# A change to a kernel

A Trainium2 kernel in Tile. Each change is traced through the code before it is run; then its result is given, and at the end why.

## The inputs

From the reference program:

~~~python
D_MODEL = 1024
BATCH = 1
SEQ = 512
DEPTH = 1
DEC_BATCH = 1
DEC_SEQ = 256
PAST_LEN = 128
RWKV_HEADS = 8
RWKV_HEAD_DIM = 64
RWKV_WIDTH = RWKV_HEADS * RWKV_HEAD_DIM
DECAY_LORA = 64
ICLR_LORA = 64
GATE_LORA = 128
RET_HEADS = 4
RET_HEAD_DIM = 128
RET_WIDTH = RET_HEADS * RET_HEAD_DIM
RET_CHUNK = 128
ROPE_BASE = 10000.0
D_FF = 2816
RWKV_COLS = 3 * RWKV_WIDTH + DECAY_LORA + ICLR_LORA + GATE_LORA
RET_COLS = 4 * RET_WIDTH
IN_COLS = RWKV_COLS + RET_COLS + 2 * D_MODEL
ALPHA = (2.0 * DEPTH) ** 0.25
BETA = (8.0 * DEPTH) ** -0.25
LN_EPS = 1e-5
RWKV_GN_EPS = 64e-5
RET_GN_EPS = 1e-6
F32 = jnp.float32
kernel_name = 'hybrid_rwkv7_retention_macaron_encoder'
_first_inputs = setup_inputs
_narrow_inputs = setup_inputs
~~~

The reference program's inputs, by name, type and shape:

~~~text
x_prompt: float32 [1, 512, 1024]
x_sample: float32 [1, 256, 1024]
ffn1_up: float32 [1, 1024, 5632]
ffn1_down: float32 [1, 2816, 1024]
ln1_g: float32 [1, 1024]
ln1_b: float32 [1, 1024]
w_in: float32 [1, 1024, 5888]
shift_prev: float32 [1, 1792]
shift_next: float32 [1, 1792]
rwkv_w0: float32 [1, 2, 512]
rwkv_w2: float32 [1, 2, 64, 512]
rwkv_a0: float32 [1, 2, 512]
rwkv_a2: float32 [1, 2, 64, 512]
rwkv_g2: float32 [1, 128, 512]
rwkv_k_k: float32 [1, 512]
rwkv_k_a: float32 [1, 512]
rwkv_r_k: float32 [1, 8, 64]
rwkv_lnx_g: float32 [1, 512]
rwkv_lnx_b: float32 [1, 512]
w_branch_a: float32 [1, 512, 1024]
w_branch_b: float32 [1, 512, 1024]
w_out: float32 [1, 1024, 1024]
ln2_g: float32 [1, 1024]
ln2_b: float32 [1, 1024]
ffn2_up: float32 [1, 1024, 5632]
ffn2_down: float32 [1, 2816, 1024]
ln3_g: float32 [1, 1024]
ln3_b: float32 [1, 1024]
~~~

## The kernel

This version passes the check below.

~~~python
from contextlib import ExitStack
import numpy as np
import concourse.bass as bass
import concourse.tile as tile
from concourse import mybir
F32 = mybir.dt.float32
F32R = mybir.dt.float32r
BF16 = mybir.dt.bfloat16
AF = mybir.ActivationFunctionType
ALU = mybir.AluOpType
AX = mybir.AxisListType
PSUM = bass.MemoryType.PSUM
DRAM = bass.MemoryType.DRAM
P = 128
D = 1024
KT = D // P
TP, TS = 512, 256
T = TP + TS
SEGS = ((0, TP), (TP, T))
FF = 2816
NF = FF // P
W = 512
NFT = W // P
NH = 64
C = 64
NC = T // C
RH = 4
ALPHA = 2.0 ** 0.25
LN_EPS = 1e-5
KAPPA = float(np.exp(-0.5))
RET_OFF = 384
RET_W = RET_OFF + TP
V_LN = {1: 0, 2: 16, 3: 32}
V_SP, V_SN, V_W0, V_A0 = 48, 62, 76, 84
V_KK, V_KA, V_RK, V_LG, V_LB = 92, 96, 100, 104, 108
NV = 112
class Builder:
    def __init__(self, ctx, tc, I, O, dbg=None):
        self.tc, self.nc, self.I, self.O, self.dbg = tc, tc.nc, I, O, dbg or {}
        self.const = ctx.enter_context(tc.tile_pool(name="const", bufs=1))
        self.wp = ctx.enter_context(tc.tile_pool(name="wp", bufs=2))
        self.xp = ctx.enter_context(tc.tile_pool(name="xp", bufs=8))
        self.ps2 = ctx.enter_context(tc.tile_pool(name="ps2", bufs=2, space=PSUM))
        self.ps1 = ctx.enter_context(tc.tile_pool(name="ps1", bufs=4, space=PSUM))
        self.dram = ctx.enter_context(tc.tile_pool(name="dr", bufs=1, space=DRAM))
        self.bp = None
        self.n = 0
    def nm(self, s):
        self.n += 1
        return f"{s}{self.n}"
    def pool(self, ctx, name, bufs):
        return ctx.enter_context(self.tc.tile_pool(name=self.nm(name), bufs=bufs))
    def b3(self, s, pool=None):
        return (pool or self.bp).tile([P, T], F32, tag="b3", name=self.nm(s))
    def mmps(self):
        return self.ps2.tile([P, T], F32, tag="mm", name=self.nm("mm"))
    def bank(self):
        return self.ps1.tile([P, 512], F32, tag="bk", name=self.nm("bk"))
    def small(self, w, x):
        out = []
        for a, b in SEGS:
            ps = self.bank()[:, :b - a]
            self.nc.tensor.matmul(ps, w, x[:, a:b], start=True, stop=True)
            out.append((a, b, ps))
        return out
    def dump(self, key, ap, dst=None):
        if key in self.dbg:
            self.nc.sync.dma_start(self.dbg[key] if dst is None else dst(self.dbg[key]), ap)
    def load(self, name, shape, pool=None):
        t = (pool or self.const).tile(shape, F32, name=self.nm(name))
        self.nc.sync.dma_start(t, self.I[name])
        return t
    def consts(self):
        nc = self.nc
        self.vec = vec = self.load("vec", [P, NV])
        self.eps = self.const.tile([P, 4], F32, name="eps")
        for i, v in enumerate((4 * LN_EPS, LN_EPS, 64e-5, 1e-6)):
            nc.vector.memset(self.eps[:, i:i + 1], v)
        self.ones = self.const.tile([P, P], F32, name="ones")
        nc.vector.memset(self.ones, 1.0 / D)
        self.onesd = self.const.tile([P, P], F32, name="onesd")
        nc.vector.memset(self.onesd, 1.0 / P)
        self.ident = self.load("ident", [P, P])
        self.bones = self.load("bones", [P, P])
        self.bmean = self.const.tile([P, P], F32, name="bmean")
        nc.scalar.mul(self.bmean, self.bones, 1.0 / NH)
        self.mask = self.load("mask", [P, 1, 2, C])
        self.flip = self.load("flip", [C, C])
        self.vm = self.const.tile([P, 14], F32, name="vm")
        nc.vector.tensor_tensor(out=self.vm, in0=vec[:, V_SP:V_SP + 14], in1=vec[:, V_SN:V_SN + 14], op=ALU.add)
        nc.vector.tensor_scalar(self.vm, self.vm, -1.0, 1.0, ALU.mult, ALU.add)
        self.ka1 = self.const.tile([P, 4], F32, name="ka1")
        nc.vector.tensor_scalar(self.ka1, vec[:, V_KA:V_KA + 4], -1.0, 1.0, ALU.mult, ALU.add)
        self.ka2 = self.const.tile([P, 4], F32, name="ka2")
        nc.vector.tensor_scalar(self.ka2, self.ka1, 2.0, None, ALU.mult)
    def vcol(self, i):
        return self.vec[:, i:i + 1]
    def wtile(self, src, dims):
        nc = self.nc
        n = dims[0] * dims[1]
        raw = self.wp.tile([P, D], F32, tag="wr", name=self.nm("wr"))[:, :n]
        hi = self.wp.tile([P, D], F32R, tag="wh", name=self.nm("wh"))[:, :n]
        lo = self.wp.tile([P, D], F32R, tag="wl", name=self.nm("wl"))[:, :n]
        nc.sync.dma_start(raw.rearrange("p (a b) -> p a b", b=dims[1]), src)
        nc.scalar.copy(hi, raw)
        nc.vector.tensor_tensor(out=lo, in0=raw, in1=hi.bitcast(F32), op=ALU.subtract)
        return tuple(t.rearrange("p (a b) -> p a b", b=dims[1]) for t in (hi, lo))
    def split(self, src, hi, lo):
        self.nc.scalar.copy(hi, src)
        self.nc.vector.tensor_tensor(out=lo, in0=src, in1=hi.bitcast(F32), op=ALU.subtract)
    def mm3(self, ps, wt, xs, segs=SEGS):
        wh, wl = wt
        n = len(xs)
        for k, (xh, xl) in enumerate(xs):
            for i, (w, x) in enumerate(((wh, xh), (wh, xl), (wl, xh))):
                for a, b in segs:
                    self.nc.tensor.matmul(ps[:, a:b], w[:, k], x[:, a:b], start=(k == 0 and i == 0),
                                          stop=(k == n - 1 and i == 2))
    def mmf(self, ps, w, x, segs=SEGS):
        for a, b in segs:
            self.nc.tensor.matmul(ps[:, a:b], w, x[:, a:b], start=True, stop=True)
    def proj(self, i):
        ps = self.mmps()
        self.mm3(ps, self.wtile(self.I["w_in"][i], (KT, P)), self.xs)
        return ps
    def xpair(self):
        h = self.xp.tile([P, T], F32R, tag="xh", name=self.nm("xh"))
        l = self.xp.tile([P, T], F32R, tag="xl", name=self.nm("xl"))
        return h, l
    def rsqrt(self, p, eps, o, t):
        nc = self.nc
        nc.scalar.activation(o, p, AF.Ln, bias=eps)
        nc.scalar.activation(o, o, AF.Exp, scale=-0.5)
        nc.vector.tensor_tensor(out=t, in0=o, in1=o, op=ALU.mult)
        nc.vector.scalar_tensor_tensor(out=t, in0=p, scalar=eps, in1=t, op0=ALU.add, op1=ALU.mult)
        nc.vector.scalar_tensor_tensor(out=o, in0=t, scalar=3.0, in1=o, op0=ALU.subtract, op1=ALU.mult)
    def layer_norm(self, pool, z, idx, eps_i, xs, seg, out=None):
        nc = self.nc
        g0 = V_LN[idx]
        a, b = seg
        n = b - a
        t2 = lambda s: pool.tile([P, TP], F32, tag="ln" + s, name=self.nm("ln"))[:, :n]
        acc, rs, tmp = t2("a"), t2("r"), t2("t")
        nc.vector.tensor_tensor(out=acc, in0=z[0][:, a:b], in1=z[1][:, a:b], op=ALU.add)
        for k in range(2, KT):
            nc.vector.tensor_tensor(out=acc, in0=acc, in1=z[k][:, a:b], op=ALU.add)
        mean = self.bank()[:, :n]
        nc.tensor.matmul(mean, self.ones, acc, start=True, stop=True)
        acc2 = t2("a")
        for k in range(KT):
            nc.vector.tensor_tensor(out=z[k][:, a:b], in0=z[k][:, a:b], in1=mean, op=ALU.subtract)
            dst = t2("s") if k else acc2
            nc.scalar.activation(dst, z[k][:, a:b], AF.Square)
            if k:
                nc.vector.tensor_tensor(out=acc2, in0=acc2, in1=dst, op=ALU.add)
        var = self.bank()[:, :n]
        nc.tensor.matmul(var, self.ones, acc2, start=True, stop=True)
        self.rsqrt(var, self.eps[:, eps_i:eps_i + 1], rs, tmp)
        for k in range(KT):
            zk = z[k][:, a:b]
            nc.vector.scalar_tensor_tensor(out=zk, in0=zk, scalar=-0.5, in1=rs, op0=ALU.mult, op1=ALU.mult)
            nc.scalar.activation(zk, zk, AF.Identity, bias=self.vcol(g0 + 8 + k), scale=self.vcol(g0 + k))
            if xs is not None:
                self.split(zk, xs[k][0][:, a:b], xs[k][1][:, a:b])
            if out is not None:
                nc.sync.dma_start(out[:, k, a:b], zk)
    def ffn(self, z, xs, up, down, after):
        nc = self.nc
        chunks, j = [], 0
        for n in (8, 7, 7):
            chunks.append(list(range(j, j + n)))
            j += n
        with ExitStack() as ctx:
            hp = self.pool(ctx, "hp", 9)
            hs = {}
            def do_up(j):
                pg = self.mmps()
                self.mm3(pg, self.wtile(up[j, :, 0], (KT, P)), xs)
                s = self.b3("s")
                nc.scalar.activation(s, pg, AF.Silu)
                pu = self.mmps()
                self.mm3(pu, self.wtile(up[j, :, 1], (KT, P)), xs)
                nc.vector.tensor_tensor(out=s, in0=s, in1=pu, op=ALU.mult)
                h = hp.tile([P, T], F32R, tag="hh", name=self.nm("hh"))
                l = hp.tile([P, T], F32R, tag="hl", name=self.nm("hl"))
                self.split(s, h, l)
                hs[j] = (h, l)
            def do_down(ci, segs=SEGS):
                ch = chunks[ci]
                a, b = segs[0][0], segs[-1][1]
                for n in range(KT):
                    ps = self.mmps()
                    self.mm3(ps, self.wtile(down[n, :, ch[0]:ch[-1] + 1], (len(ch), P)), [hs[j] for j in ch], segs)
                    if ci == 0:
                        nc.vector.scalar_tensor_tensor(out=z[n], in0=z[n], scalar=2.0 * ALPHA, in1=ps,
                                                       op0=ALU.mult, op1=ALU.add)
                    else:
                        nc.vector.tensor_tensor(out=z[n][:, a:b], in0=z[n][:, a:b], in1=ps[:, a:b], op=ALU.add)
            for ci, ch in enumerate(chunks):
                for q, j in enumerate(ch):
                    do_up(j)
                    if q == 0 and ci:
                        do_down(ci - 1)
            for seg in SEGS:
                do_down(len(chunks) - 1, (seg,))
                after(seg)
    def rope(self, ps, hi, lo):
        nc = self.nc
        sw, t = self.b3("sw", self.rb), self.b3("rt", self.rb)
        nc.scalar.copy(sw[0:NH], ps[NH:P])
        nc.scalar.copy(sw[NH:P], ps[0:NH])
        for a, b in SEGS:
            nc.vector.tensor_tensor(out=t[:, a:b], in0=ps[:, a:b], in1=self.cos[:, :b - a], op=ALU.mult)
            nc.vector.tensor_tensor(out=sw[:, a:b], in0=sw[:, a:b], in1=self.sin[:, :b - a], op=ALU.mult)
        nc.vector.tensor_tensor(out=t, in0=t, in1=sw, op=ALU.add)
        self.split(t, hi, lo)
    def ret_pools(self, ctx):
        rp = self.rp = self.pool(ctx, "rp", 1)
        self.rb = self.pool(ctx, "rb", 3)
        self.cos = self.load("cos", [P, TP], rp)
        self.sin = self.load("sin", [P, TP], rp)
    def ret_values(self, hp):
        nc, I, rp = self.nc, self.I, self.rp
        vh = rp.tile([P, 6, 256], F32R, tag="vh", name=self.nm("vh"))
        vl = rp.tile([P, 6, 256], F32R, tag="vl", name=self.nm("vl"))
        pv = [self.mmps(), self.mmps()]
        ws = []
        for kh in range(2):
            i = 22 + 2 * hp
            src = I["w_in"][i:i + 2, :, 4 * kh:4 * kh + 4].rearrange("w p k c -> p w k c")
            raw = self.wp.tile([P, 2, 4, P], F32, tag="wr", name=self.nm("wr"))
            wh = self.wp.tile([P, 2, 4, P], F32R, tag="wh", name=self.nm("wh"))
            wl = self.wp.tile([P, 2, 4, P], F32R, tag="wl", name=self.nm("wl"))
            for w in range(2):
                nc.sync.dma_start(raw[:, w], src[:, w])
            self.split(raw, wh, wl)
            ws.append((wh, wl))
        for tt in range(6):
            dst = pv[tt // 3][:, (tt % 3) * 256:(tt % 3) * 256 + 256]
            ts = slice(tt * P, tt * P + P)
            for k in range(KT):
                xh, xl = self.xs[k]
                wh, wl = ws[k // 4]
                for q, (x, w) in enumerate(((xh, wh), (xh, wl), (xl, wh))):
                    nc.tensor.matmul(dst, x[:, ts], w[:, :, k % 4], start=(k == 0 and q == 0),
                                     stop=(k == KT - 1 and q == 2))
        for g in range(2):
            v = self.b3("v", self.rb)
            nc.scalar.copy(v, pv[g])
            mu = rp.tile([P, 6, 1], F32, tag="mu", name=self.nm("mu"))
            v3 = v.rearrange("p (a e) -> p a e", e=P)
            nc.vector.tensor_reduce(out=mu, in_=v3, op=ALU.add, axis=AX.X)
            nc.vector.tensor_scalar(mu, mu, 1.0 / P, None, ALU.mult)
            nc.vector.tensor_tensor(out=v3, in0=v3, in1=mu.to_broadcast([P, 6, P]), op=ALU.subtract)
            sl = slice(3 * g, 3 * g + 3)
            self.split(v.rearrange("p (a e) -> p a e", e=256), vh[:, sl], vl[:, sl])
        self.rv = (vh, vl)
    def ret_head(self, h, yd):
        nc, I, rp = self.nc, self.I, self.rp
        hc = slice(h % 2 * P, h % 2 * P + P)
        vh, vl = (t[:, :, hc] for t in self.rv)
        qk = []
        for part in range(2):
            hi = rp.tile([P, T], F32R, tag=f"qh{part}", name=self.nm("qh"))
            lo = rp.tile([P, T], F32R, tag=f"ql{part}", name=self.nm("ql"))
            self.rope(self.proj(14 + 4 * part + h), hi, lo)
            qk.append((hi, lo))
        (qh, ql), (kh, kl) = qk
        G = rp.tile([P, RET_W], F32, tag="G", name=self.nm("G"))
        nc.sync.dma_start(G, I["ret"][h])
        op = self.mmps()
        o = [op[:, :TP], op[:, TP:T]]
        for (a, b), od in zip(SEGS, o):
            n = b - a
            nj = n // P
            for j in range(nj):
                sc = self.bank()[:, :n]
                js = slice(a + j * P, a + j * P + P)
                for q, (k, x) in enumerate(((kh, qh), (kh, ql), (kl, qh))):
                    nc.tensor.matmul(sc, k[:, js], x[:, a:b], start=(q == 0), stop=(q == 2))
                s = rp.tile([P, TP], F32, tag="s", name=self.nm("s"))[:, :n]
                g0 = RET_OFF - j * P
                nc.vector.tensor_tensor(out=s, in0=sc, in1=G[:, g0:g0 + n], op=ALU.mult)
                sh = rp.tile([P, TP], F32R, tag="sh", name=self.nm("sh"))[:, :n]
                sl = rp.tile([P, TP], F32R, tag="sl", name=self.nm("sl"))[:, :n]
                self.split(s, sh, sl)
                tt = a // P + j
                for q, (v, x) in enumerate(((vh, sh), (vh, sl), (vl, sh))):
                    nc.tensor.matmul(od, v[:, tt], x, start=(j == 0 and q == 0), stop=(j == nj - 1 and q == 2))
        rs, sq = self.b3("ors", self.rb), self.b3("osq", self.rb)
        nc.scalar.activation(sq, op, AF.Square)
        for a, b, var in self.small(self.onesd, sq):
            self.rsqrt(var, self.eps[:, 3:4], rs[:, a:b], sq[:, a:b])
        nc.vector.scalar_tensor_tensor(out=rs, in0=op, scalar=-0.5, in1=rs, op0=ALU.mult, op1=ALU.mult)
        gs = self.b3("gs", self.rb)
        nc.scalar.activation(gs, self.proj(26 + h), AF.Silu)
        nc.vector.tensor_tensor(out=rs, in0=rs, in1=gs, op=ALU.mult)
        nc.sync.dma_start(yd[h], rs)
        self.dump("yb", rs, lambda d: d[:, h])
    def shift(self, i):
        nc = self.nc
        ps = self.proj(i)
        o = self.b3("u")
        nc.scalar.activation(o, ps, AF.Copy, scale=self.vm[:, i:i + 1])
        for a, b in SEGS:
            nc.vector.scalar_tensor_tensor(out=o[:, a + 1:b], in0=ps[:, a:b - 1], scalar=self.vcol(V_SP + i),
                                           in1=o[:, a + 1:b], op0=ALU.mult, op1=ALU.add)
            nc.vector.scalar_tensor_tensor(out=o[:, a:b - 1], in0=ps[:, a + 1:b], scalar=self.vcol(V_SN + i),
                                           in1=o[:, a:b - 1], op0=ALU.mult, op1=ALU.add)
        return o
    def prep(self):
        nc = self.nc
        dt = lambda n, w: self.dram.tile([n, P, w], F32, name=self.nm("dd"))
        self.ard, self.kbd, self.vrd, self.ydd = dt(8, 2 * T), dt(8, 2 * T), dt(8, T), dt(8, T)
        self.bvd, self.ggd = dt(4, T), dt(4, T)
        self.pcs = self.const.tile([P, 2 * NFT, NC, 1], F32, name="pcs")
        with ExitStack() as ctx:
            pp = self.pp = self.pool(ctx, "pp", 1)
            self.bp = self.pool(ctx, "b3", 15)
            lo = self.load("lora", [P, 2, W], pp)
            g2 = self.load("g2", [P, W], pp)
            self.reset = pp.tile([P, NC, C], BF16, name="reset")
            nc.vector.memset(self.reset, 1.0)
            nc.vector.memset(self.reset[:, :, 0:1], 0.0)
            lt = pp.tile([P, T], F32, name="lt")
            u = self.shift(12)
            nc.scalar.activation(lt[0:64], u[0:64], AF.Tanh)
            nc.scalar.copy(lt[64:P], u[64:P])
            sg = self.shift(13)
            nc.scalar.activation(sg, sg, AF.Sigmoid)
            for f in range(NFT):
                g = self.b3("g")
                for a, b, ps in self.small(g2[:, f * P:f * P + P], sg):
                    nc.scalar.copy(g[:, a:b], ps)
                nc.sync.dma_start(self.ggd[f], g)
            for f in range(NFT):
                self.prep_f(f, lt, lo[:, :, f * P:f * P + P])
    def prep_f(self, f, lt, lo):
        nc, pp = self.nc, self.pp
        ch = lambda t: t.rearrange("p (c t) -> p c t", t=C)
        k = self.shift(4 + f)
        kk, t, m = self.b3("kk"), self.b3("t"), self.b3("m")
        nc.scalar.activation(kk, k, AF.Copy, scale=self.vcol(V_KK + f))
        nc.scalar.activation(t, kk, AF.Square)
        for a, b, ss in self.small(self.bones, t):
            nc.vector.tensor_scalar(m[:, a:b], ss, 1e-24, 65536.0, ALU.max, ALU.mult)
        nc.scalar.activation(t, m, AF.Ln)
        nc.scalar.activation(t, t, AF.Exp, scale=-0.5)
        nc.vector.tensor_tensor(out=m, in0=m, in1=t, op=ALU.mult)
        nc.vector.tensor_tensor(out=m, in0=m, in1=t, op=ALU.mult)
        nc.vector.scalar_tensor_tensor(out=t, in0=m, scalar=3.0, in1=t, op0=ALU.subtract, op1=ALU.mult)
        nc.vector.scalar_tensor_tensor(out=kk, in0=kk, scalar=-128.0, in1=t, op0=ALU.mult, op1=ALU.mult)
        r = self.shift(f)
        aa = []
        for d in range(2):
            u = 2 * f + d
            rev = (lambda t: t[:, ::-1]) if d else (lambda t: t)
            e2, e1, c = self.b3("e2"), self.b3("e1"), self.b3("c")
            for p, q, zw in self.small(lo[0:64, d], lt[0:64]):
                nc.scalar.activation(e1[:, p:q], zw, AF.Sigmoid, bias=self.vcol(V_W0 + 4 * d + f))
            a = self.b3("a")
            for p, q, za in self.small(lo[64:P, d], lt[64:P]):
                nc.scalar.activation(a[:, p:q], za, AF.Sigmoid, bias=self.vcol(V_A0 + 4 * d + f))
            nc.vector.tensor_tensor_scan(c, self.reset.rearrange("p c t -> p (c t)"), rev(e1), 0.0, ALU.mult, ALU.add)
            nc.scalar.activation(e1, c, AF.Exp, scale=-KAPPA)
            nc.scalar.activation(e2, c, AF.Exp, scale=KAPPA)
            aa.append(a)
            ar = pp.tile([P, NC, 2, C], F32, tag="ar", name=self.nm("ar"))
            kb = pp.tile([P, NC, 2, C], F32, tag="kb", name=self.nm("kb"))
            e1c, e2c, kkc = ch(e1), ch(e2), ch(rev(kk))
            nc.scalar.copy(self.pcs[:, u], e1c[:, :, C - 1:C])
            nc.scalar.copy(ar[:, :, 1, 0:1], kkc[:, :, 0:1])
            nc.vector.tensor_tensor(out=ar[:, :, 1, 1:C], in0=kkc[:, :, 1:C], in1=e1c[:, :, 0:C - 1], op=ALU.mult)
            nc.vector.tensor_tensor(out=ar[:, :, 0], in0=ch(rev(r)), in1=e1c, op=ALU.mult)
            kt, bt, ac = kb[:, :, 0], kb[:, :, 1], ch(rev(a))
            nc.scalar.activation(kt, ac, AF.Identity, bias=self.ka1[:, f:f + 1], scale=self.vcol(V_KA + f))
            nc.vector.tensor_tensor(out=kt, in0=kt, in1=ch(rev(k)), op=ALU.mult)
            nc.vector.tensor_tensor(out=kt, in0=kt, in1=e2c, op=ALU.mult)
            nc.vector.tensor_tensor(out=bt, in0=ac, in1=kkc, op=ALU.mult)
            nc.vector.scalar_tensor_tensor(out=bt, in0=bt, scalar=-1.0, in1=e2c, op0=ALU.mult, op1=ALU.mult)
            nc.sync.dma_start(self.ard[u], ar.rearrange("p c a t -> p (c a t)"))
            nc.sync.dma_start(self.kbd[u], kb.rearrange("p c a t -> p (c a t)"))
        v = self.shift(8 + f)
        vc = self.b3("vc")
        for a, b, vmean in self.small(self.bmean, v):
            nc.vector.tensor_tensor(out=vc[:, a:b], in0=v[:, a:b], in1=vmean, op=ALU.subtract)
        nc.sync.dma_start(self.vrd[2 * f], vc)
        vr = self.b3("vr")
        nc.scalar.copy(vr, vc[:, ::-1])
        nc.sync.dma_start(self.vrd[2 * f + 1], vr)
        q = aa[0]
        nc.vector.tensor_tensor(out=q, in0=q, in1=aa[1], op=ALU.add)
        nc.scalar.activation(q, q, AF.Identity, bias=self.ka2[:, f:f + 1], scale=self.vcol(V_KA + f))
        nc.vector.tensor_tensor(out=q, in0=q, in1=k, op=ALU.mult)
        nc.vector.scalar_tensor_tensor(out=q, in0=q, scalar=self.vcol(V_RK + f), in1=r, op0=ALU.mult, op1=ALU.mult)
        for a, b, bon in self.small(self.bones, q):
            nc.vector.tensor_tensor(out=v[:, a:b], in0=v[:, a:b], in1=bon, op=ALU.mult)
        nc.sync.dma_start(self.bvd[f], v)
    def gates(self, i0, i1, gd):
        for i in range(i0, i1):
            t = self.b3("gt", self.rb)
            self.nc.scalar.activation(t, self.proj(30 + i), AF.Sigmoid)
            self.nc.sync.dma_start(gd[i], t)
    def scan(self, yb, gd):
        nc = self.nc
        with ExitStack() as ctx:
            self.sp = sp = self.pool(ctx, "sp", 2)
            self.sbd = {}
            for d in range(2):
                for q in range(2):
                    t = sp.tile([P, P], F32, name=self.nm("sbd"), bufs=1)
                    nc.gpsimd.memset(t, 0.0)
                    self.sbd[d, q] = t
            for u in range(2 * NFT):
                self.unit(u)
                if u % 4 == 0:
                    self.ret_values(u // 4)
                if u % 2 == 0:
                    self.ret_head(u // 2, yb)
                else:
                    i = u // 2 * 4
                    self.gates(i, i + 4, gd)
    def unit(self, u):
        nc, sp = self.nc, self.sp
        d = u % 2
        flat = lambda t: t.rearrange("p a t -> p (a t)")
        ar = sp.tile([P, NC, 2, C], F32, tag="ar", name=self.nm("ar"))
        kb = sp.tile([P, NC, 2, C], F32, tag="kb", name=self.nm("kb"), bufs=1)
        vr = sp.tile([P, T], F32, tag="vr", name=self.nm("vr"), bufs=1)
        nc.sync.dma_start(kb.rearrange("p c a t -> p (c a t)"), self.kbd[u])
        nc.sync.dma_start(ar.rearrange("p c a t -> p (c a t)"), self.ard[u])
        nc.sync.dma_start(vr, self.vrd[u])
        sc = sp.tile([P, NC, 2, 3, C], F32, tag="sc", name=self.nm("sc"))
        vu = sp.tile([P, NC, 2, C], F32, tag="vu", name=self.nm("vu"))
        for g in range(3):
            cs = slice(4 * g, 4 * g + 4)
            pb = [self.bank().rearrange("p (c a s) -> p c a s", a=2, s=C) for _ in range(2)]
            for i in range(4):
                c = 4 * g + i
                for h in range(2):
                    hs = slice(64 * h, 64 * h + 64)
                    nc.tensor.matmul(flat(pb[h][:, i]), flat(kb[hs, c]), flat(ar[hs, c]), start=True, stop=True)
            for h in range(2):
                nc.vector.tensor_tensor(out=sc[:, cs, h, 0:3:2], in0=pb[h], in1=self.mask.to_broadcast([P, 4, 2, C]),
                                        op=ALU.mult)
        x = self.invert_load(sc)
        for g in range(3):
            cs = slice(4 * g, 4 * g + 4)
            pt = self.bank().rearrange("p (c h s) -> p c h s", h=2, s=C)
            for i in range(4):
                nc.tensor.transpose(flat(pt[:, i]), flat(kb[:, 4 * g + i]), self.ident)
            nc.scalar.copy(sc[:, cs, :, 1], pt)
            pt = self.bank().rearrange("p (c s) -> p c s", s=P)
            for i in range(2):
                c0 = (4 * g + 2 * i) * C
                nc.tensor.transpose(pt[:, i], vr[:, c0:c0 + P], self.ident)
            for e in range(2):
                nc.scalar.copy(vu[0:64, 4 * g + e:4 * g + 4:2].rearrange("p c h t -> p c (h t)"),
                               pt[64 * e:64 * e + 64, 0:2])
            pw = self.bank().rearrange("p (c h s) -> p c h s", h=2, s=C)
            for i in range(4):
                c = 4 * g + i
                for h in range(2):
                    nc.tensor.matmul(pw[64:P, i, h], sc[0:64, c, h, 2], vu[0:64, c, h], start=True, stop=True)
            nc.scalar.copy(vu[64:P, cs], pw[64:P])
        self.invert(sc, x)
        for i in range(8):
            for q in range(2):
                c0, n = ((4, 8), (0, 4))[q] if d else ((0, 8), (8, 4))[q]
                if i < n:
                    self.step(d, q, i, c0 + i, i == n - 1, ar, sc, vu, self.pcs[:, u])
        yt = sp.tile([P, T], F32, tag="yt", name=self.nm("yt"), bufs=1)
        for a, b in SEGS:
            py = self.bank()[:, :b - a]
            for c in range(a // C, b // C):
                cd = NC - 1 - c if d else c
                nc.tensor.transpose(py[:, c * C - a:c * C + C - a], flat(ar[0:64, cd]),
                                    self.flip if d else self.ident[0:64, 0:64])
            nc.scalar.copy(yt[:, a:b], py)
        nc.sync.dma_start(self.ydd[u], yt)
    def invert_load(self, sc):
        nc, sp = self.nc, self.sp
        d1 = self.dram.tile([2, 24, 32, 32], F32, name=self.nm("d1"))
        x = sp.tile([48, 32, 32], F32, tag="x", name=self.nm("x"), bufs=1)
        blk = [sc[64 + 32 * i:96 + 32 * i, :, :, 2, 32 * i:32 * i + 32].rearrange("p c h t -> p (c h) t")
               for i in range(2)]
        for i in range(2):
            nc.sync.dma_start(d1[i].rearrange("b r c -> r b c"), blk[i])
        nc.sync.dma_start(x, d1.rearrange("i b r c -> (i b) r c"))
        return x, blk
    def invert(self, sc, xb):
        nc, sp = self.nc, self.sp
        x, blk = xb
        d2 = self.dram.tile([2, 24, 32, 32], F32, name=self.nm("d2"))
        tm = sp.tile([48, 240], F32, tag="xt", name=self.nm("xt"), bufs=1)
        for t in range(30, 0, -1):
            n = 31 - t
            tv = tm[:, :t * n].rearrange("p (a b) -> p a b", b=n)
            nc.vector.tensor_tensor(out=tv, in0=x[:, 0:t, t:t + 1].to_broadcast([48, t, n]),
                                    in1=x[:, t:t + 1, t + 1:].to_broadcast([48, t, n]), op=ALU.mult)
            nc.vector.tensor_tensor(out=x[:, 0:t, t + 1:], in0=x[:, 0:t, t + 1:], in1=tv, op=ALU.add)
        nc.vector.memset(x.rearrange("p a b -> p (a b)")[:, ::33], 1.0)
        nc.sync.dma_start(d2.rearrange("i b r c -> (i b) r c"), x)
        for i in range(2):
            nc.sync.dma_start(blk[i], d2[i].rearrange("b r c -> r b c"))
        xt = sp.tile([P, 24, 32], F32, tag="xtr", name=self.nm("xtr"), bufs=1)
        sc2 = sc.rearrange("p c h a t -> p (c h) a t")[:, :, 2]
        nc.vector.transpose(out=xt[64:96], in_=sc2[64:96, :, 0:32])
        for lo, hi in ((0, 16), (16, 24)):
            pq = self.bank().rearrange("p (b s) -> p b s", s=32)
            for b in range(lo, hi):
                nc.tensor.matmul(pq[96:P, b - lo], sc2[64:96, b, 32:64], xt[64:96, b], start=True, stop=True)
            nc.vector.tensor_copy(xt[96:P, lo:hi], pq[96:P, :hi - lo])
            pq = self.bank().rearrange("p (b s) -> p b s", s=32)
            for b in range(lo, hi):
                nc.tensor.matmul(pq[64:96, b - lo], xt[96:P, b], sc2[96:P, b, 32:64], start=True, stop=True)
            nc.vector.tensor_copy(sc2[64:96, lo:hi, 32:64], pq[64:96, :hi - lo])
    def step(self, d, s, i, c, last, ar, sc, vu, pc):
        nc, sp = self.nc, self.sp
        flat = lambda t: t.rearrange("p a t -> p (a t)")
        y = flat(ar[0:64, c])
        S = self.sbd[d, s]
        st = self.bank()
        pw, pu, ps = st[:, 0:128], st[64:P, 128:256], st[:, 256:384]
        w = vu[64:P, c]
        if i:
            nc.tensor.matmul(pw, flat(ar[:, c]), S, start=True, stop=True)
            wt = sp.tile([P, 2, C], F32, tag=f"wt{s}", name=self.nm("wt"), bufs=1)
            nc.vector.tensor_tensor(out=flat(wt[64:P]), in0=pw[64:P], in1=flat(w), op=ALU.add)
            nc.scalar.copy(y, pw[0:64])
            w = wt[64:P]
            sd = sp.tile([P, P], F32, tag=f"sd{s}", name=self.nm("sd"), bufs=1)
            nc.scalar.activation(sd, S, AF.Copy, scale=pc[:, c])
        for h in range(2):
            nc.tensor.matmul(pu[:, 64 * h:64 * h + 64], sc[64:P, c, h, 2], w[:, h], start=True, stop=True)
        nc.vector.tensor_copy(flat(vu[64:P, c]), pu)
        for h in range(2):
            nc.tensor.matmul(ps[:, 64 * h:64 * h + 64], flat(sc[:, c, h, 0:2]), vu[:, c, h], start=True, stop=True)
        if not last:
            for h in range(2):
                hs = slice(64 * h, 64 * h + 64)
                if i:
                    nc.vector.scalar_tensor_tensor(out=S[hs, hs], in0=ps[64:P, hs], scalar=pc[hs, c],
                                                   in1=sd[hs, hs], op0=ALU.mult, op1=ALU.add)
                else:
                    nc.vector.tensor_scalar(S[hs, hs], ps[64:P, hs], pc[hs, c], None, ALU.mult)
        if i:
            nc.vector.tensor_tensor(out=y, in0=ps[0:64], in1=y, op=ALU.add)
        else:
            nc.scalar.copy(y, ps[0:64])
    def branch(self, raws, pool):
        out = []
        for raw in raws:
            h = pool.tile([P, T], F32R, tag="yh", name=self.nm("yh"))
            l = pool.tile([P, T], F32R, tag="yl", name=self.nm("yl"))
            self.split(raw, h, l)
            out.append((h, l))
        return out
    def load_b3(self, src):
        t = self.b3("ld")
        self.nc.sync.dma_start(t, src)
        return t
    def finish(self, f):
        nc = self.nc
        y, y1 = self.load_b3(self.ydd[2 * f]), self.load_b3(self.ydd[2 * f + 1])
        bv, g = self.load_b3(self.bvd[f]), self.load_b3(self.ggd[f])
        nc.vector.tensor_tensor(out=y, in0=y, in1=y1, op=ALU.add)
        sq, rs = y1, self.b3("yrs")
        nc.scalar.activation(sq, y, AF.Square)
        for a, b, var in self.small(self.bmean, sq):
            self.rsqrt(var, self.eps[:, 2:3], rs[:, a:b], sq[:, a:b])
        nc.vector.scalar_tensor_tensor(out=y, in0=y, scalar=-0.5, in1=rs, op0=ALU.mult, op1=ALU.mult)
        nc.scalar.activation(y, y, AF.Identity, bias=self.vcol(V_LB + f), scale=self.vcol(V_LG + f))
        nc.vector.tensor_tensor(out=y, in0=y, in1=bv, op=ALU.add)
        nc.vector.tensor_tensor(out=y, in0=y, in1=g, op=ALU.mult)
        self.dump("ya", y, lambda dd: dd[:, f])
        return y
    def merge(self, zp, yb, gd):
        nc, I = self.nc, self.I
        with ExitStack() as ctx0:
            mp = self.pool(ctx0, "mp", 8)
            ms = []
            with ExitStack() as ctx:
                self.bp = self.pool(ctx, "b3", 11)
                yp = self.pool(ctx, "yp", 4)
                m = [self.b3("m", zp) for _ in range(KT)]
                for part, (w, g0) in enumerate((("w_b", KT), ("w_a", 0))):
                    if part:
                        ys = self.branch((self.finish(f) for f in range(NFT)), yp)
                    else:
                        ys = self.branch((self.load_b3(yb[h]) for h in range(RH)), yp)
                    for n in range(KT):
                        s = self.load_b3(gd[g0 + n])
                        ps = self.mmps()
                        self.mm3(ps, self.wtile(I[w][n], (4, P)), ys)
                        if part:
                            nc.vector.tensor_tensor(out=s, in0=s, in1=ps, op=ALU.mult)
                            nc.vector.tensor_tensor(out=m[n], in0=m[n], in1=s, op=ALU.add)
                            h = mp.tile([P, T], F32R, tag="mh", name=self.nm("mh"))
                            l = mp.tile([P, T], F32R, tag="ml", name=self.nm("ml"))
                            self.split(m[n], h, l)
                            ms.append((h, l))
                            self.dump("mix", m[n], lambda d: d[:, n])
                        else:
                            nc.vector.tensor_tensor(out=m[n], in0=s, in1=ps, op=ALU.mult)
            lp = self.pool(ctx0, "lp", 2)
            z = [self.b3("z", zp) for _ in range(KT)]
            for n in range(KT):
                h, l = self.xs[n]
                nc.scalar.mul(z[n], h.bitcast(F32), ALPHA)
                nc.vector.scalar_tensor_tensor(out=z[n], in0=l.bitcast(F32), scalar=ALPHA, in1=z[n], op0=ALU.mult, op1=ALU.add)
            self.xs = [self.xpair() for _ in range(KT)]
            for seg in SEGS:
                a, b = seg
                for n in range(KT):
                    ps = self.mmps()
                    self.mm3(ps, self.wtile(I["w_out"][n], (KT, P)), ms, (seg,))
                    nc.vector.tensor_tensor(out=z[n][:, a:b], in0=z[n][:, a:b], in1=ps[:, a:b], op=ALU.add)
                self.layer_norm(lp, z, 2, 1, self.xs, seg)
        return z
    def build(self, stages=9):
        nc, I, O = self.nc, self.I, self.O
        yb = self.dram.tile([4, P, T], F32, name="ybd")
        gd = self.dram.tile([2 * KT, P, T], F32, name="gd")
        with ExitStack() as ctx:
            zp = self.pool(ctx, "zp", 8)
            self.bp = self.pool(ctx, "b3", 3)
            lp = self.pool(ctx, "lp", 2)
            z = [self.b3("z", zp) for _ in range(KT)]
            xs = [self.xpair() for _ in range(KT)]
            for a, b in SEGS:
                for k in range(KT):
                    nc.sync.dma_start(z[k][:, a:b], I["xT"][:, k, a:b])
                    self.split(z[k][:, a:b], xs[k][0][:, a:b], xs[k][1][:, a:b])
            self.consts()
            def after(seg):
                if seg[0] == 0:
                    self.xs = [self.xpair() for _ in range(KT)]
                self.layer_norm(lp, z, 1, 0, self.xs, seg)
            self.ffn(z, xs, I["f1u"], I["f1d"], after)
            for k in range(KT):
                self.dump("x1", z[k], lambda d: d[:, k])
        with ExitStack() as ctx:
            self.ret_pools(ctx)
            self.prep()
            self.scan(yb, gd)
        with ExitStack() as ctx:
            zp = self.pool(ctx, "zp", 8)
            z = self.merge(zp, yb, gd)
            for k in range(KT):
                self.dump("x2", z[k], lambda d: d[:, k])
            self.bp = self.pool(ctx, "b3", 3)
            lp = self.pool(ctx, "lp", 2)
            self.ffn(z, self.xs, I["f2u"], I["f2d"], lambda seg: self.layer_norm(lp, z, 3, 0, None, seg, O["y"]))
def tokens_t(a, b):
    x = np.concatenate([a.reshape(TP, D), b.reshape(TS, D)], 0)
    return np.ascontiguousarray(x.T.reshape(KT, P, T).transpose(1, 0, 2))
def host_arrays(inputs):
    g = {k: np.asarray(v) for k, v in inputs.items()}
    A = {}
    A["xT"] = tokens_t(g["x_prompt"], g["x_sample"])
    for n, (u, d) in (("1", ("ffn1_up", "ffn1_down")), ("2", ("ffn2_up", "ffn2_down"))):
        A[f"f{n}u"] = g[u][0].reshape(KT, P, 2, NF, P).transpose(3, 1, 2, 0, 4)
        A[f"f{n}d"] = g[d][0].reshape(NF, P, KT, P).transpose(2, 1, 0, 3)
    w_in = g["w_in"][0]
    cols = np.arange(w_in.shape[1])
    q0 = 3 * W + 256
    for part in range(2):
        for h in range(RH):
            s = q0 + part * W + h * P
            cols[s:s + P] = s + np.concatenate([np.arange(0, P, 2), np.arange(1, P, 2)])
    A["w_in"] = w_in[:, cols].reshape(KT, P, 46, P).transpose(2, 1, 0, 3)
    A["w_a"] = g["w_branch_a"][0].reshape(4, P, KT, P).transpose(2, 1, 0, 3)
    A["w_b"] = g["w_branch_b"][0].reshape(4, P, KT, P).transpose(2, 1, 0, 3)
    A["w_out"] = g["w_out"][0].reshape(KT, P, KT, P).transpose(2, 1, 0, 3)
    rows = [g[k][0].reshape(-1, P) for k in (
        "ln1_g", "ln1_b", "ln2_g", "ln2_b", "ln3_g", "ln3_b", "shift_prev", "shift_next", "rwkv_w0", "rwkv_a0",
        "rwkv_k_k", "rwkv_k_a", "rwkv_r_k", "rwkv_lnx_g", "rwkv_lnx_b")]
    A["vec"] = np.concatenate(rows, 0).T
    A["lora"] = np.concatenate([g["rwkv_w2"][0].transpose(1, 0, 2), g["rwkv_a2"][0].transpose(1, 0, 2)], 0)
    A["g2"] = g["rwkv_g2"][0]
    f32 = np.float32
    A["ident"] = np.eye(P, dtype=f32)
    A["bones"] = np.kron(np.eye(2), np.ones((NH, NH))).astype(f32)
    s = np.arange(C)
    strict = (s[:, None] < s[None, :]).astype(f32)
    incl = (s[:, None] <= s[None, :]).astype(f32)
    A["mask"] = np.tile(np.concatenate([incl, strict], 1), (2, 1)).reshape(P, 1, 2, C)
    A["flip"] = np.ascontiguousarray(np.eye(C, dtype=f32)[::-1])
    angle = np.float32(1.0) / np.power(np.float32(10000.0), np.linspace(0.0, 1.0, NH, dtype=f32))
    theta = (np.arange(TP, dtype=f32)[None, :] * np.concatenate([angle, angle])[:, None]).astype(f32)
    A["cos"] = np.cos(theta).astype(f32)
    A["sin"] = (np.sin(theta) * np.where(np.arange(P) < NH, -1.0, 1.0)[:, None]).astype(f32)
    m = np.arange(RET_W)[None, :] - RET_OFF - np.arange(P)[:, None]
    gam = 1.0 - 2.0 ** (-5.0 - np.arange(RH))
    A["ret"] = np.stack([(gm ** np.abs(m)) * (P ** -0.5) for gm in gam]).astype(f32)
    return {k: np.ascontiguousarray(v) for k, v in A.items()}
_OUTS = {"y": (P, KT, T)}
def kernel(**inputs):
    import concourse.bacc as _bacc
    import concourse.tile as _tile
    from concourse.bass_utils import run_bass_kernel_spmd as _run
    arrays = host_arrays(inputs)
    nc = _bacc.Bacc("TRN2", target_bir_lowering=False, num_devices=1)
    I = {k: nc.dram_tensor(f"in_{k}", v.shape, mybir.dt.from_np(v.dtype), kind="ExternalInput").ap()
         for k, v in arrays.items()}
    O = {k: nc.dram_tensor(f"out_{k}", s, F32, kind="ExternalOutput").ap() for k, s in _OUTS.items()}
    with _tile.TileContext(nc) as tc, ExitStack() as ctx:
        Builder(ctx, tc, I, O).build()
    r = _run(nc, [{f"in_{k}": v for k, v in arrays.items()}], core_ids=[0])
    y = r.results[0]["out_y"].transpose(1, 0, 2).reshape(D, T).T
    return (np.ascontiguousarray(y[:TP]).reshape(1, TP, D), np.ascontiguousarray(y[TP:]).reshape(1, TS, D))
~~~

## The check

Each version is built for the chip and then run in the instruction-level simulator with its race detector on. The run must end, and the outputs must be finite and agree with the reference within bounds. A version can fail by a data race, a semaphore race, a deadlock, NaN or inf, wrong values, a read of memory that it has not written, or a refusal by the build. The simulator fills memory that was never written with NaN and refuses most reads of bytes that still belong to an earlier tile. Tile gives a tile its slot at its first write; tiles of one tag take their slots in the order in which the code first writes them, while other ready work may be reordered; a deadlock over slots is found when the kernel is built.

## Change 1, to the kernel above

~~~diff
--- before.py
+++ after.py
@@ -41,7 +41,7 @@
         self.wp = ctx.enter_context(tc.tile_pool(name="wp", bufs=2))
         self.xp = ctx.enter_context(tc.tile_pool(name="xp", bufs=8))
         self.ps2 = ctx.enter_context(tc.tile_pool(name="ps2", bufs=2, space=PSUM))
-        self.ps1 = ctx.enter_context(tc.tile_pool(name="ps1", bufs=4, space=PSUM))
+        self.ps1 = ctx.enter_context(tc.tile_pool(name="ps1", bufs=2, space=PSUM))
         self.dram = ctx.enter_context(tc.tile_pool(name="dr", bufs=1, space=DRAM))
         self.bp = None
         self.n = 0
@@ -54,8 +54,8 @@
         return (pool or self.bp).tile([P, T], F32, tag="b3", name=self.nm(s))
     def mmps(self):
         return self.ps2.tile([P, T], F32, tag="mm", name=self.nm("mm"))
-    def bank(self):
-        return self.ps1.tile([P, 512], F32, tag="bk", name=self.nm("bk"))
+    def bank(self, tag="pc"):
+        return self.ps1.tile([P, 512], F32, tag=tag, name=self.nm(tag))
     def small(self, w, x):
         out = []
         for a, b in SEGS:
@@ -255,7 +255,7 @@
             sl = slice(3 * g, 3 * g + 3)
             self.split(v.rearrange("p (a e) -> p a e", e=256), vh[:, sl], vl[:, sl])
         self.rv = (vh, vl)
-    def ret_head(self, h, yd):
+    def ret_head(self, h, yd, fill):
         nc, I, rp = self.nc, self.I, self.rp
         hc = slice(h % 2 * P, h % 2 * P + P)
         vh, vl = (t[:, :, hc] for t in self.rv)
@@ -270,37 +270,40 @@
         nc.sync.dma_start(G, I["ret"][h])
         op = self.mmps()
         o = [op[:, :TP], op[:, TP:T]]
-        for (a, b), od in zip(SEGS, o):
-            n = b - a
-            nj = n // P
-            for j in range(nj):
-                sc = self.bank()[:, :n]
+        for j in range(TP // P):
+            sp_ = self.mmps()
+            parts = [(a, b, od) for (a, b), od in zip(SEGS, o) if a + j * P < b]
+            for a, b, od in parts:
                 js = slice(a + j * P, a + j * P + P)
                 for q, (k, x) in enumerate(((kh, qh), (kh, ql), (kl, qh))):
-                    nc.tensor.matmul(sc, k[:, js], x[:, a:b], start=(q == 0), stop=(q == 2))
-                s = rp.tile([P, TP], F32, tag="s", name=self.nm("s"))[:, :n]
-                g0 = RET_OFF - j * P
-                nc.vector.tensor_tensor(out=s, in0=sc, in1=G[:, g0:g0 + n], op=ALU.mult)
-                sh = rp.tile([P, TP], F32R, tag="sh", name=self.nm("sh"))[:, :n]
-                sl = rp.tile([P, TP], F32R, tag="sl", name=self.nm("sl"))[:, :n]
-                self.split(s, sh, sl)
-                tt = a // P + j
+                    nc.tensor.matmul(sp_[:, a:b], k[:, js], x[:, a:b], start=(q == 0), stop=(q == 2))
+            fill()
+            m = parts[-1][1]
+            s = self.b3("s", self.rb)
+            sh = rp.tile([P, T], F32R, tag="sh", name=self.nm("sh"))
+            sl = rp.tile([P, T], F32R, tag="sl", name=self.nm("sl"))
+            g0 = RET_OFF - j * P
+            for a, b, od in parts:
+                nc.vector.tensor_tensor(out=s[:, a:b], in0=sp_[:, a:b], in1=G[:, g0:g0 + b - a], op=ALU.mult)
+            self.split(s[:, :m], sh[:, :m], sl[:, :m])
+            for a, b, od in parts:
+                tt, nj = a // P + j, (b - a) // P
                 for q, (v, x) in enumerate(((vh, sh), (vh, sl), (vl, sh))):
-                    nc.tensor.matmul(od, v[:, tt], x, start=(j == 0 and q == 0), stop=(j == nj - 1 and q == 2))
+                    nc.tensor.matmul(od, v[:, tt], x[:, a:b], start=(j == 0 and q == 0), stop=(j == nj - 1 and q == 2))
         rs, sq = self.b3("ors", self.rb), self.b3("osq", self.rb)
         nc.scalar.activation(sq, op, AF.Square)
-        for a, b, var in self.small(self.onesd, sq):
-            self.rsqrt(var, self.eps[:, 3:4], rs[:, a:b], sq[:, a:b])
+        var = self.mmps()
+        self.mmf(var, self.onesd, sq)
+        self.rsqrt(var, self.eps[:, 3:4], rs, sq)
         nc.vector.scalar_tensor_tensor(out=rs, in0=op, scalar=-0.5, in1=rs, op0=ALU.mult, op1=ALU.mult)
         gs = self.b3("gs", self.rb)
         nc.scalar.activation(gs, self.proj(26 + h), AF.Silu)
         nc.vector.tensor_tensor(out=rs, in0=rs, in1=gs, op=ALU.mult)
         nc.sync.dma_start(yd[h], rs)
         self.dump("yb", rs, lambda d: d[:, h])
-    def shift(self, i):
+    def shift(self, i, o):
         nc = self.nc
         ps = self.proj(i)
-        o = self.b3("u")
         nc.scalar.activation(o, ps, AF.Copy, scale=self.vm[:, i:i + 1])
         for a, b in SEGS:
             nc.vector.scalar_tensor_tensor(out=o[:, a + 1:b], in0=ps[:, a:b - 1], scalar=self.vcol(V_SP + i),
@@ -316,30 +319,32 @@
         self.pcs = self.const.tile([P, 2 * NFT, NC, 1], F32, name="pcs")
         with ExitStack() as ctx:
             pp = self.pp = self.pool(ctx, "pp", 1)
-            self.bp = self.pool(ctx, "b3", 15)
             lo = self.load("lora", [P, 2, W], pp)
             g2 = self.load("g2", [P, W], pp)
             self.reset = pp.tile([P, NC, C], BF16, name="reset")
             nc.vector.memset(self.reset, 1.0)
             nc.vector.memset(self.reset[:, :, 0:1], 0.0)
             lt = pp.tile([P, T], F32, name="lt")
-            u = self.shift(12)
+            u = self.shift(12, self.t3("t"))
             nc.scalar.activation(lt[0:64], u[0:64], AF.Tanh)
             nc.scalar.copy(lt[64:P], u[64:P])
-            sg = self.shift(13)
+            sg = self.shift(13, self.t3("r"))
             nc.scalar.activation(sg, sg, AF.Sigmoid)
             for f in range(NFT):
-                g = self.b3("g")
+                g = self.t3("e1")
                 for a, b, ps in self.small(g2[:, f * P:f * P + P], sg):
                     nc.scalar.copy(g[:, a:b], ps)
                 nc.sync.dma_start(self.ggd[f], g)
             for f in range(NFT):
                 self.prep_f(f, lt, lo[:, :, f * P:f * P + P])
+    def t3(self, tag):
+        bufs = {"k": 2, "r": 2, "kk": 2, "e1": 2, "a": 3, "vc": 2}.get(tag, 1)
+        return self.pp.tile([P, T], F32, tag=tag, name=self.nm(tag), bufs=bufs)
     def prep_f(self, f, lt, lo):
         nc, pp = self.nc, self.pp
         ch = lambda t: t.rearrange("p (c t) -> p c t", t=C)
-        k = self.shift(4 + f)
-        kk, t, m = self.b3("kk"), self.b3("t"), self.b3("m")
+        k = self.shift(4 + f, self.t3("k"))
+        kk, t, m = self.t3("kk"), self.t3("t"), self.t3("m")
         nc.scalar.activation(kk, k, AF.Copy, scale=self.vcol(V_KK + f))
         nc.scalar.activation(t, kk, AF.Square)
         for a, b, ss in self.small(self.bones, t):
@@ -350,15 +355,15 @@
         nc.vector.tensor_tensor(out=m, in0=m, in1=t, op=ALU.mult)
         nc.vector.scalar_tensor_tensor(out=t, in0=m, scalar=3.0, in1=t, op0=ALU.subtract, op1=ALU.mult)
         nc.vector.scalar_tensor_tensor(out=kk, in0=kk, scalar=-128.0, in1=t, op0=ALU.mult, op1=ALU.mult)
-        r = self.shift(f)
+        r = self.shift(f, self.t3("r"))
         aa = []
         for d in range(2):
             u = 2 * f + d
             rev = (lambda t: t[:, ::-1]) if d else (lambda t: t)
-            e2, e1, c = self.b3("e2"), self.b3("e1"), self.b3("c")
+            e2, e1, c = self.t3("e2"), self.t3("e1"), self.t3("c")
             for p, q, zw in self.small(lo[0:64, d], lt[0:64]):
                 nc.scalar.activation(e1[:, p:q], zw, AF.Sigmoid, bias=self.vcol(V_W0 + 4 * d + f))
-            a = self.b3("a")
+            a = self.t3("a")
             for p, q, za in self.small(lo[64:P, d], lt[64:P]):
                 nc.scalar.activation(a[:, p:q], za, AF.Sigmoid, bias=self.vcol(V_A0 + 4 * d + f))
             nc.vector.tensor_tensor_scan(c, self.reset.rearrange("p c t -> p (c t)"), rev(e1), 0.0, ALU.mult, ALU.add)
@@ -380,12 +385,12 @@
             nc.vector.scalar_tensor_tensor(out=bt, in0=bt, scalar=-1.0, in1=e2c, op0=ALU.mult, op1=ALU.mult)
             nc.sync.dma_start(self.ard[u], ar.rearrange("p c a t -> p (c a t)"))
             nc.sync.dma_start(self.kbd[u], kb.rearrange("p c a t -> p (c a t)"))
-        v = self.shift(8 + f)
-        vc = self.b3("vc")
+        v = self.shift(8 + f, self.t3("v"))
+        vc = self.t3("vc")
         for a, b, vmean in self.small(self.bmean, v):
             nc.vector.tensor_tensor(out=vc[:, a:b], in0=v[:, a:b], in1=vmean, op=ALU.subtract)
         nc.sync.dma_start(self.vrd[2 * f], vc)
-        vr = self.b3("vr")
+        vr = self.t3("vc")
         nc.scalar.copy(vr, vc[:, ::-1])
         nc.sync.dma_start(self.vrd[2 * f + 1], vr)
         q = aa[0]
@@ -396,11 +401,10 @@
         for a, b, bon in self.small(self.bones, q):
             nc.vector.tensor_tensor(out=v[:, a:b], in0=v[:, a:b], in1=bon, op=ALU.mult)
         nc.sync.dma_start(self.bvd[f], v)
-    def gates(self, i0, i1, gd):
-        for i in range(i0, i1):
-            t = self.b3("gt", self.rb)
-            self.nc.scalar.activation(t, self.proj(30 + i), AF.Sigmoid)
-            self.nc.sync.dma_start(gd[i], t)
+    def gate(self, i, gd):
+        t = self.b3("gt", self.rb)
+        self.nc.scalar.activation(t, self.proj(30 + i), AF.Sigmoid)
+        self.nc.sync.dma_start(gd[i], t)
     def scan(self, yb, gd):
         nc = self.nc
         with ExitStack() as ctx:
@@ -413,13 +417,11 @@
                     self.sbd[d, q] = t
             for u in range(2 * NFT):
                 self.unit(u)
-                if u % 4 == 0:
-                    self.ret_values(u // 4)
-                if u % 2 == 0:
-                    self.ret_head(u // 2, yb)
-                else:
-                    i = u // 2 * 4
-                    self.gates(i, i + 4, gd)
+            todo = iter(range(2 * KT))
+            for h in range(RH):
+                if h % 2 == 0:
+                    self.ret_values(h // 2)
+                self.ret_head(h, yb, lambda: self.gate(next(todo), gd))
     def unit(self, u):
         nc, sp = self.nc, self.sp
         d = u % 2
@@ -471,7 +473,7 @@
                     self.step(d, q, i, c0 + i, i == n - 1, ar, sc, vu, self.pcs[:, u])
         yt = sp.tile([P, T], F32, tag="yt", name=self.nm("yt"), bufs=1)
         for a, b in SEGS:
-            py = self.bank()[:, :b - a]
+            py = self.bank("st")[:, :b - a]
             for c in range(a // C, b // C):
                 cd = NC - 1 - c if d else c
                 nc.tensor.transpose(py[:, c * C - a:c * C + C - a], flat(ar[0:64, cd]),
@@ -520,7 +522,7 @@
         flat = lambda t: t.rearrange("p a t -> p (a t)")
         y = flat(ar[0:64, c])
         S = self.sbd[d, s]
-        st = self.bank()
+        st = self.bank("st")
         pw, pu, ps = st[:, 0:128], st[64:P, 128:256], st[:, 256:384]
         w = vu[64:P, c]
         if i:
~~~

### Trace

1. Hunks in order.
- `ps1` goes from 4 buffers to 2; `bank(tag="pc")` now has two tags, `pc` and `st`.
- `ret_head` gains `fill`. Its score tile moves from `bank()` to `mmps()`, tag `mm` with 2 slots. Both segments share one score tile, `fill()` runs between the score matmuls and the multiply, `s` moves from `rp` tag `s` to `self.rb` tag `b3` (3 slots), and `sh`/`sl` grow to T columns.
- The variance in `ret_head` uses one `mmps()` tile and one `rsqrt`.
- `shift(i, o)` takes its output tile; `prep` and `prep_f` use per-tag tiles from `t3` in `pp`; the 15-slot `b3` pool goes.
- `gates` becomes `gate(i, gd)`. `scan` runs all eight units first, then four heads with gates as fill.
- `py` and the step's `st` use tag `st`.

2. PSUM space. An `mm` tile is 768·4 = 3072 bytes, padded to two 2 KiB banks; 2 slots take 4 banks. `pc` and `st` take 2 each. The total is 8 of 8 banks, so it fits.

3. SBUF space in `prep`. `t3` has k, r, kk, e1, vc at 2, a at 3, and t, m, e2, c, v at 1: 10 + 3 + 5 = 18 tiles, 55296 bytes, against 15 before.
The rest per partition: const about 4320; `wp` 2·3·4096 = 24576; `xp` 16·3072 = 49152; `rp` = cos/sin 4096 + vh/vl 12288 + mu 24 + q/k 12288 + G 3584 + sh/sl 6144 = 38424; `rb` 9216; the other `pp` tiles 4096 + 2048 + 1536 + 3072 + 12288 = 23040.
The sum is about 204,000. The Trainium skill's SBUF page gives about 208 KiB usable, 212,992 bytes. About 9 KB is left, enough for padding.

4. Slots in `prep`. Does any one-slot tag wait on itself? `u` takes `t`, is read into `lt`, and is dead before `prep_f`'s `t`. `sg` holds one `r` slot through the `g` loop and the first `r` takes the other.
Per f, `a` needs two tiles, and `aa[0]` lives until the `bvd` store. The next f's first `a` takes the third slot and its second takes `aa[1]`'s, which is free after `q`'s add. `vc` and `vr` use two slots at once, and the next pair waits only for stores. `e2` and `c` die within one direction. `small` holds two `pc` banks, issues both matmuls, then the readers free them. Nothing circular.

5. Banks in `unit`. `pb` holds two `pc` tiles, freed by the masked multiplies. `pt`, `pt`, `pw` and the `pq` tiles follow, each freed by its own copy. `layer_norm` holds `mean`, then `var`. In `step` each `st` tile is read out within the step, and two chains alternate on two slots; `py` comes after all of them. Two slots per tag are enough.

6. Indices in `ret_head`. At j = 0 and 1, `a + j * P < b` holds for both segments (512 + 128 = 640 < 768), so m = 768. At j = 2, 512 + 256 = 768 is not below 768, so only segment 0 remains and m = 512, likewise at j = 3.
`g0` runs 384, 256, 128, 0, with widest end 384 + 512 = 896 = `RET_W`. `tt` is j or 4 + j. Segment 1 stops at j = 1 with nj = 2, segment 0 at j = 3. The two `od` parts lie in different banks, so one `start` does not clear the other's bits. The unwritten columns of `s` at j = 2 and 3 are not read, because `split` and the matmuls stop at 512. Gates: 4 heads · 4 calls = 16 = 2·KT, so `next(todo)` never runs out. The arithmetic is right.

7. `mm` slots in `ret_head`, with first writes in code order. `op = self.mmps()` gets its slot only at its first matmul.
- j = 0: the score tile sp0 takes slot A. `fill()` writes gate 0's projection in slot B. `activation(t, self.proj(30 + i), AF.Sigmoid)` writes gt0, tag `b3` in `rb`, and frees B. Then `tensor_tensor(out=s[:, a:b], in0=sp_[:, a:b]...)` writes s0, also `rb` tag `b3`, and frees A. `op` is then written by `nc.tensor.matmul(od, ...)` and takes one slot, which it holds until `scalar_tensor_tensor(out=rs, in0=op, ...)` after the loop.
- j = 1: sp1 takes the other slot. `fill()` now wants a third `mm` tile for gate 1's projection, and there are only two slots.

8. Question: can sp1 be released while gate 1 waits? Its only readers are the two multiplies by `G`, which write s1. The data of s1 does not depend on gate 1, so reordering across engines might seem to save it.
But s1 is `self.b3("s", self.rb)`, and gate 1's `t = self.b3("gt", self.rb)` has the same pool and tag. In code order gt1 is first written inside `fill()`, before s1. Tiles of one tag are first written in that order, so s1 cannot be first written before gt1.
The circle: gate 1's projection needs a slot from sp1; sp1 needs the multiply into s1; s1 comes after the first write of gt1; gt1 is written by the activation that reads gate 1's projection.

9. Other exits from the circle. `op` cannot free its slot: its last reads follow j = 3. Nor can its first write be delayed past gate 1, because the `mm` order is sp0, gate0, op, sp1, gate1. The third `rb` buffer does not help either, since the order within the tag binds and not the count. The circle occurs for h = 0 at j = 1 on every schedule.

10. The rest of the head. The final `var = self.mmps()` beside `op` would use both slots, and `proj(26 + h)` would follow after `var` is read, with no circle. `sq` is first written before `rs` and neither waits on the other's slot. `rsqrt` over 768 columns reads `var` only after both matmuls.

11. Weighing: space, indices, accumulation flags and the `prep` tags close. One fault remains, met on every schedule: the slot circle between tag `mm` and `rb`'s tag `b3` at the second key block of the first head. A deadlock over slots is found when the kernel is built, so the forecast is a deadlock before any value is computed. The remaining doubt is how strictly the order within a tag binds across engines.

Verdict before the run: it deadlocks (chance of passing: 6 in 100).

### Result

The version deadlocked.

~~~text
DeadlockException: Deadlock detected!
Tile G1274_9763 (needed by I-9764, InstDMACopy from kernel.py::270) is waiting for a slot of tag 'G' of pool 'rp446' (bufs=1); all of that tag's slots are held by G1212_9255.
Tile wh1245_9492 (needed by I-9495, InstTensorCopy from kernel.py::105) is waiting for a slot of tag 'wh' of pool 'wp' (bufs=2); all of that tag's slots are held by wh1227_9346, wh1236_9421.
Tile wr1261_9630 (needed by I-9633, InstDMACopy from kernel.py::104) is waiting for a slot of tag 'wr' of pool 'wp' (bufs=2); all of that tag's slots are held by wr1244_9491, wr1255_9570.
Tile mm1225_9344 (needed by I-9351, InstMatmult from kernel.py::117) is waiting for a slot of tag 'mm' of pool 'ps2' (bufs=2); all of that tag's slots are held by mm1213_9257, mm1223_9336.
If the tiles on a line above must be live at the same time, raise bufs= for their tag or give some of them another tag.
  line 710, in kernel: with _tile.TileContext(nc) as tc, ExitStack() as ctx:
~~~

## Trying a fix

Steps 7 and 8 found this circle. Recounting names, `mm1225` is gate 1's projection; holders `mm1213` and `mm1223` are `op` and the second score tile. The other lines follow from it. A repair must let the score tile go before `fill()`, while staying within tag `mm`.

~~~diff
--- before.py
+++ after.py
@@ -278,5 +278,4 @@
                 for q, (k, x) in enumerate(((kh, qh), (kh, ql), (kl, qh))):
                     nc.tensor.matmul(sp_[:, a:b], k[:, js], x[:, a:b], start=(q == 0), stop=(q == 2))
-            fill()
             m = parts[-1][1]
             s = self.b3("s", self.rb)
@@ -286,4 +285,5 @@
             for a, b, od in parts:
                 nc.vector.tensor_tensor(out=s[:, a:b], in0=sp_[:, a:b], in1=G[:, g0:g0 + b - a], op=ALU.mult)
+            fill()
             self.split(s[:, :m], sh[:, :m], sl[:, :m])
             for a, b, od in parts:
~~~

With `fill()` after both multiplies, `s` precedes `gt` in `rb`, and the score tile's last reader needs nothing from the gate. Beside `op`, score and gate tiles then take turns in one `mm` slot. The gate matmuls still stand between score and value matmuls. No byte or bank is added; `s` and `gt` fit three slots, and their order closes no circle. The remaining risk is a fault that the deadlock hid, which looks small. Chance of passing: 89 in 100.

The patched version passed the check.

The run confirms that the order of `fill()` was the fault, and shows no hidden second one; the patched version was not run on a chip. The patch cures it. From j = 1 on, `op` holds one `mm` slot, so the gate matmuls cannot overlap the multiplies: they wait until the multiplies free the score tile's slot. At j = 0 `op` holds none yet, and nothing in the slots forbids that overlap. "A repair must let the score tile go before `fill()`" is false: giving `gt` a tag other than `b3` would also break the circle, because `s` would not wait for `gt`.

## Why change 1 failed

The rule is the one stated under the check: tiles of one tag are first written in code order. A callback between a tile's write and its reader puts its own tiles ahead of the reader's output where they share its tag.

Before the change, the score tile came from `bank()`, a tag apart from `mm`, and gates ran outside `ret_head`. No gate projection therefore asked for an `mm` slot while a score tile and `op` held both. The message gives the slot wait but does not name tag `b3`; that link rests on the code.

On a chip. The build stops while the instructions are being ordered, so no program exists and nothing reaches a chip.

The trace in hindsight. The forecast was right. Steps 7 and 8 decided it, and they hold.

Step 4 is false at "`aa[0]` lives until the `bvd` store": that store reads `v`, and `q` is last read by the matmuls of `small(self.bones, q)`. Its closure on three `a` slots stands. "the next pair waits only for stores" is also too narrow: the slot of `vc` is freed only after the copy into `vr` has read it as well. That copy waits for nothing of the next pair, so no circle follows.

The patched version keeps the lines of steps 2 to 6 and 10, so its run supports their conclusions in the simulator.

Step 11's doubt, order within a tag across engines, is settled by the rule under the check; the message agrees with it but does not name it.

To carry over. When a callback is inserted between the write of a tile and its reader, list in code order the first writes of every tag that the callback shares with that tile or with the reader's output, and count the slots already held, including long-lived accumulators.
